# A change to a kernel

A Trainium2 kernel in Tile. Each change is traced through the code before it is run; then its result is given, and at the end why.

## The inputs

From the reference program:

~~~python
D_MODEL = 1024
BATCH = 1
SEQ = 2048
DEPTH = 1
CHUNK = 64
QBLOCK = 128
EPS = 1e-6
NEG_INF = -1e30
DA_HEADS = 4
DA_QK_DIM = 64
DA_V_DIM = 128
DA_WIDTH = DA_HEADS * DA_V_DIM
GDN_HEADS = 4
GDN_K_DIM = 128
GDN_V_DIM = 128
GDN_WIDTH = GDN_HEADS * GDN_V_DIM
CONV_K = 4
GDN_CONV_DIM = 2 * GDN_HEADS * GDN_K_DIM + GDN_HEADS * GDN_V_DIM
N_BRANCH = 2
N_GROUPS = 4
EXPERTS_PER_GROUP = 8
N_EXPERTS = N_GROUPS * EXPERTS_PER_GROUP
TOP_K = 2
D_EXPERT = 512
MOE_BLOCK = 128
IN_SPLITS = [DA_HEADS * 2 * DA_QK_DIM, DA_HEADS * 2 * DA_QK_DIM, DA_HEADS * DA_V_DIM,
             GDN_HEADS * GDN_K_DIM, GDN_HEADS * GDN_K_DIM, GDN_HEADS * GDN_V_DIM, GDN_HEADS * GDN_V_DIM,
             GDN_HEADS, GDN_HEADS, N_BRANCH * D_MODEL]
D_IN = sum(IN_SPLITS)
kernel_name = 'hybrid_diffattn_gdn_hmoe_adaln'
~~~

The reference program's inputs, by name, type and shape:

~~~text
x: float32 [1, 2048, 1024]
c: float32 [1, 1024]
w_ada: float32 [1, 1024, 6144]
b_ada: float32 [1, 6144]
norm1_gain: float32 [1, 1024]
w_in: float32 [1, 1024, 5640]
da_q_norm: float32 [1, 64]
da_k_norm: float32 [1, 64]
da_lambda_q1: float32 [1, 64]
da_lambda_k1: float32 [1, 64]
da_lambda_q2: float32 [1, 64]
da_lambda_k2: float32 [1, 64]
da_out_norm: float32 [1, 128]
gdn_conv: float32 [1, 4, 1536]
gdn_a_log: float32 [1, 4]
gdn_dt_bias: float32 [1, 4]
gdn_out_norm: float32 [1, 128]
w_branch_a: float32 [1, 512, 1024]
w_branch_b: float32 [1, 512, 1024]
w_out: float32 [1, 1024, 1024]
norm2_gain: float32 [1, 1024]
w_group: float32 [1, 1024, 4]
b_group: float32 [1, 4]
w_router: float32 [1, 1024, 32]
b_router: float32 [1, 32]
w1: float32 [1, 32, 1024, 512]
w3: float32 [1, 32, 1024, 512]
w2: float32 [1, 32, 512, 1024]
~~~

## The kernel

This version passes the check below. Parts that the changes do not touch are left out, as marked.

~~~python
import math
from contextlib import ExitStack
import concourse.bass as bass
import concourse.tile as tile
from concourse import mybir
from concourse.masks import make_identity
F32 = mybir.dt.float32
F32R = mybir.dt.float32r
I32 = mybir.dt.int32
U32 = mybir.dt.uint32
AF = mybir.ActivationFunctionType
ALU = mybir.AluOpType
# ... lines 13 to 16 left out
S = 2048
D = 1024
NT = S // P
KT = D // P
NS = 4
TS = S // NS
# ... lines 23 to 30 left out
NLO, NHI, NRAW = 12, 12, 11
NBLK = NEXP + N2 + N3
SLABS = [3, 0, 1, 2]
# ... lines 34 to 69 left out
class K:
# ... lines 71 to 130 left out
    def phase1(self):
# ... lines 132 to 143 left out
        with ExitStack() as ctx:
            E = ctx.enter_context
# ... lines 146 to 159 left out
            wp = st.enter_context(tc.tile_pool(name="wp", bufs=1, reuse_waits="tile"))
            ax = ExitStack()
            wk = ax.enter_context(tc.tile_pool(name="ada", bufs=1, reuse_waits="tile"))
# ... lines 163 to 206 left out
            wk = st.enter_context(tc.tile_pool(name="wk", bufs=2, reuse_waits="tile"))
            hh = [hp.tile([P, KT, TS], F32R, name=f"hh{s}") for s in range(NS)]
            hl = [hp.tile([P, KT, TS], F32R, name=f"hl{s}") for s in range(NS)]
# ... lines 210 to 224 left out
            def load_w(c0, n=512):
                his, los = [], []
                for k in range(KT):
                    raw = wp.tile([P, 512], F32, tag="raw", name=f"raw{c0}_{k}", bufs=2)
                    nc.sync.dma_start(raw[:, :n], I["w_in"][0, k * P:(k + 1) * P, c0:c0 + n])
                    hi = wp.tile([P, 512], F32R, tag="whi", name=f"whi{c0}_{k}", bufs=9)
                    lo = wp.tile([P, 512], F32R, tag="wlo", name=f"wlo{c0}_{k}", bufs=9)
                    nc.scalar.copy(hi[:, :n], raw[:, :n])
                    nc.vector.tensor_tensor(out=lo[:, :n], in0=raw[:, :n], in1=hi[:, :n].bitcast(F32), op=ALU.subtract)
# ... lines 234 to 331 left out
            def gdn_unit(which, w, h, s, ct):
# ... lines 333 to 338 left out
                nc.scalar.copy(u[:, 4 + s * TS:4 + (s + 1) * TS], pt)
                cv = wk.tile([P, TS], F32, tag="e0", name=f"cv{which}{h}{s}")
                b0 = 1 + s * TS
                nc.vector.tensor_scalar(out=cv, in0=u[:, b0:b0 + TS], scalar1=cw[:, ct:ct + 1], scalar2=None,
                                        op0=ALU.mult)
                for j in range(1, 4):
                    nc.vector.scalar_tensor_tensor(out=cv, in0=u[:, b0 + j:b0 + j + TS],
                                                   scalar=cw[:, j * 12 + ct:j * 12 + ct + 1], in1=cv,
                                                   op0=ALU.mult, op1=ALU.add)
                e = wk.tile([P, TS], F32, tag="e1", name=f"ce{which}{h}{s}")
# ... lines 349 to 369 left out
                if which != "q":
                    nc.scalar.dma_start(
                        d[f"g{which}_tok"][s * TS:(s + 1) * TS, h * P:(h + 1) * P]
                        .rearrange("(a p) b -> p a b", p=P),
                        tok.rearrange("p (a b) -> p a b", b=P))
                if which != "v":
# ... lines 376 to 381 left out
                    nc.scalar.dma_start(d[f"g{which}T"][h, :, s * TS:(s + 1) * TS], o)
# ... lines 383 to 399 left out
            def units():
# ... lines 401 to 410 left out
                for which, ct, nx in (("k", 4, 1536), ("q", 0, 2560), ("v", 8, None)):
                    w = wn
                    for h in range(H):
                        if h == 2:
                            wn = load_w(nx) if nx else load_w8()
                        for s in range(NS):
                            yield gdn_unit(which, w, h, s, ct + h)
                for s in range(NS):
# ... lines 419 to 422 left out
    def gates_and_gdn(self, ctx, sm, ps, hxp, hh, hl):
        tc, nc, I, d = self.tc, self.nc, self.i, self.d
        V, A, G, PE = nc.vector, nc.scalar, nc.gpsimd, nc.tensor
        E = ctx.enter_context
# ... lines 427 to 433 left out
        wk = E(tc.tile_pool(name="wg", bufs=2, reuse_waits="tile"))
        GB = 1
        psg = lambda name: ps.tile([P, 512], F32, tag="tp", name=name, bufs=3)
        def load_g(cc):
# ... lines 438 to 440 left out
            for q in range(2):
                raw = wk.tile([P, 4, P], F32, tag="graw", name=f"graw{cc}{q}")
                nc.sync.dma_start(raw, I["w_in"][0, q * 512:(q + 1) * 512, c0:c0 + P].rearrange("(k p) c -> p k c", p=P))
                sl = slice(q * 4, q * 4 + 4)
                A.copy(hi[:, sl, :], raw)
                V.tensor_tensor(out=lo[:, sl, :], in0=raw, in1=hi[:, sl, :].bitcast(F32), op=ALU.subtract)
            return hi, lo
        def gate_unit(w, cc, s):
# ... lines 449 to 455 left out
            e = wk.tile([P, TS], F32, tag="gt", name=f"gt{s}{cc}")
            A.activation(e, pt, AF.Tanh, scale=0.5)
            nc.scalar.dma_start(d["gate"][cc // KT, cc % KT, :, s * TS:(s + 1) * TS], e)
# ... lines 459 to 667 left out
        def units():
# ... lines 669 to 672 left out
            for cc in range(2 * KT):
                wp, w = w, wn
                for s in range(NS):
# ... lines 676 to 689 left out
    def merge_setup(self, ctx, ps):
        tc, nc, I, d = self.tc, self.nc, self.i, self.d
        V, A, G, PE = nc.vector, nc.scalar, nc.gpsimd, nc.tensor
        d["mg"] = self.dram("mg", (KT, P, S))
        c = ctx.enter_context(tc.tile_pool(name="mp", bufs=2, reuse_waits="tile"))
        self.mg, ot, wab = {}, {}, {}
        def load_o(s, n, h):
            hi = c.tile([P, TS], F32R, tag="oh", name=f"h{n}{s}{h}", bufs=NOT)
            lo = c.tile([P, TS], F32R, tag="ol", name=f"l{n}{s}{h}", bufs=NOT)
            raw = lo.bitcast(F32)
            nc.sync.dma_start(raw, d[n][h, :, s * TS:(s + 1) * TS])
            A.copy(hi, raw)
            (V if s == NS - 1 else G).tensor_tensor(out=lo, in0=raw, in1=hi.bitcast(F32), op=ALU.subtract)
            ot[n, s, h] = hi, lo
        def load_wab(s, c_):
            r = []
            for j, n in enumerate(("w_branch_a", "w_branch_b")):
                hi = c.tile([P, H, P], F32R, tag=f"wh{j}", name=f"wh{n}{s}{c_}")
                lo = c.tile([P, H, P], F32R, tag=f"wl{j}", name=f"wl{n}{s}{c_}")
                raw = c.tile([P, H, P], F32, tag="rab", name=f"rw{n}{s}{c_}")
                nc.sync.dma_start(raw, I[n][0].rearrange("(h k) c -> k h c", h=H)[:, :, c_ * P:(c_ + 1) * P])
                A.copy(hi, raw)
                G.tensor_tensor(out=lo, in0=raw, in1=hi.bitcast(F32), op=ALU.subtract)
                r.append((hi, lo))
            wab[s, c_] = r
        def merge(s, c_, pool=None, ps=ps, yb=1):
            w = wab.pop((s, c_)) if (s, c_) in wab else (load_wab(s, c_), wab.pop((s, c_)))[1]
            cn = (s, c_ + 1) if c_ + 1 < KT else (s + 1, 0)
            if cn[0] < NS:
                load_wab(*cn)
            gt = []
            for j in range(2):
                g = c.tile([P, TS], F32, tag=f"g{j}", name=f"g{j}{s}{c_}")
                nc.sync.dma_start(g, d["gate"][j, c_, :, s * TS:(s + 1) * TS])
# ... lines 724 to 737 left out
            if pool is None:
                nc.sync.dma_start(d["mg"][c_, :, s * TS:(s + 1) * TS], gt[0])
            else:
                hi = pool.tile([P, TS], F32R, tag="mh", name=f"mh{s}{c_}")
                lo = pool.tile([P, TS], F32R, tag="ml", name=f"ml{s}{c_}")
                A.copy(hi, gt[0])
                V.tensor_tensor(out=lo, in0=gt[0], in1=hi.bitcast(F32), op=ALU.subtract)
                self.mg[s, c_] = hi, lo
        self.load_o, self.load_wab, self.merge = load_o, load_wab, merge
    def phase2(self, cm):
# ... lines 748 to 750 left out
        with ExitStack() as ctx:
            E = ctx.enter_context
# ... lines 753 to 782 left out
            def kv_tiles(p, h, n):
                Kt, Vt = [None] * n, [None] * n
                for s in list(range(1, n)) + [0]:
                    Kt[s] = ah.tile([P, 2, TS], F32R, tag="K" if s else "Kz", bufs=4 if s else 2, name=f"K{p}{h}{s}")
                    Vt[s] = ah.tile([P, 4, P], F32, tag="V" if s else "Vz", bufs=4 if s else 2, name=f"V{p}{h}{s}")
                kv[p, h] = Kt, Vt
            def kv_load(p, h, n):
# ... lines 790 to 793 left out
                for s in range(n):
                    sl = slice(s * TS, (s + 1) * TS)
# ... lines 796 to 799 left out
            def q_load(h, s):
                qd = ah.tile([P, 2, TS], F32R, tag="qd", bufs=NQ, name=f"qd{h}{s}")
                ql = ah.tile([P, 2, TS], F32R, tag="ql", bufs=NQ, name=f"ql{h}{s}")
                sl = slice(s * TS, (s + 1) * TS)
# ... lines 804 to 812 left out
            def att(p, h, qt, sp_pool, w):
# ... lines 814 to 878 left out
                oT = at.tile([P, TS], F32, tag="oT", name=f"aoT{h}_{s}", bufs=1)
                A.activation(oT, tp, AF.Copy, scale=gn)
                nc.sync.dma_start(d["oTA"][h, :, s * TS:(s + 1) * TS], oT)
# ... lines 882 to 885 left out
            def units():
# ... lines 887 to 897 left out
                for i, (p, h, qt) in enumerate(todo):
                    wn = TS * (p + 2)
# ... lines 900 to 902 left out
                        spx, w = ExitStack(), wn
                        sp_pool = spx.enter_context(tc.tile_pool(name=f"sp{p}", bufs=NSP[p], reuse_waits="tile",
                                                                 side="right" if p else "left"))
                        if p == 1:
                            self.merge_setup(cm, psm)
                    if hi_ < len(heads) and (p, h) != todo[i - 1][:2]:
                        pn, hn = heads[hi_]
                        kv_load(pn, hn, pn + 2)
                        hi_ += 1
                    for pn, hn, qn in todo[i + 1:i + QA]:
                        if (hn, qn // 4) not in qs:
                            q_load(hn, qn // 4)
                    yield att(p, h, qt, sp_pool, w)
                    for it in AFTER.get(i, ()):
                        if isinstance(it, str):
                            loads(int(it[0]), it[1:])
                        else:
                            yield self.merge(*it)
                for c_ in range(KT - TAIL, KT):
                    yield self.merge(2, c_)
                self.spx = spx
            pipeline(units())
            loads(3, "oTB")
            loads(3, "oTA")
            self.spx.close()
    def phase3(self, cm):
        tc, nc, I, d = self.tc, self.nc, self.i, self.d
        V, A, G, PE = nc.vector, nc.scalar, nc.gpsimd, nc.tensor
        d["h2"] = self.dram("h2", (S, D))
        L = self.L = self.rp.tile([P, NT, 36], F32, name="logits")
        out, mg = self.out, self.mg
        with ExitStack() as ctx:
            E = ctx.enter_context
            c = E(tc.tile_pool(name="c3", bufs=1, side="right", reuse_waits="tile"))
            mr = E(tc.tile_pool(name="mr3", bufs=8, side="right", reuse_waits="tile"))
            woh = c.tile([P, KT, D], F32R, name="woh")
            wol = c.tile([P, KT, D], F32R, name="wol")
            rx = ExitStack()
            rw = rx.enter_context(tc.tile_pool(name="rw3", bufs=2, side="right", reuse_waits="tile"))
            def load_wo(k):
                raw = rw.tile([P, D], F32, tag="rwo", name=f"rwo{k}")
                nc.sync.dma_start(raw, I["w_out"][0, k * P:(k + 1) * P, :])
                A.copy(woh[:, k, :], raw)
                V.tensor_tensor(out=wol[:, k, :], in0=raw, in1=woh[:, k, :].bitcast(F32), op=ALU.subtract)
            def first():
                for c_ in range(KT):
                    load_wo(c_)
                    yield self.merge(NS - 1, c_, mr, py, 2)
            py = rx.enter_context(tc.tile_pool(name="py3", bufs=2, space=PSUM, reuse_waits="tile"))
            pipeline(first())
            rx.close()
            cm.close()
            ps = E(tc.tile_pool(name="ps3", bufs=2, space=PSUM, reuse_waits="tile"))
            c = E(tc.tile_pool(name="r3", bufs=1, reuse_waits="tile"))
            wk = E(tc.tile_pool(name="wk3", bufs=2, reuse_waits="tile"))
            ml = E(tc.tile_pool(name="ml3", bufs=8, reuse_waits="tile"))
            sm = E(tc.tile_pool(name="sm3", bufs=2, reuse_waits="tile"))
            wr = c.tile([P, KT, 72], F32R, name="wr")
            br = c.tile([P, 36], F32, name="br")
            gate1, S2, G2 = (c.tile([P, D], F32, name=n) for n in ("gate1", "S2", "G2"))
            def rows():
                for t, j in ((gate1, 2), (G2, 4), (S2, 3)):
                    nc.sync.dma_start(t, d["mods"][j - 2].partition_broadcast(P))
                    b = wk.tile([P, D], F32, tag="x", name=f"b{j}")
                    nc.sync.dma_start(b, I["b_ada"][0, j * D:(j + 1) * D].partition_broadcast(P))
                    G.tensor_tensor(out=t, in0=t, in1=b, op=ALU.add)
                b = wk.tile([P, D], F32, tag="x", name="bn2")
                nc.sync.dma_start(b, I["norm2_gain"][0].partition_broadcast(P))
                V.scalar_tensor_tensor(out=G2, in0=G2, scalar=1.0, in1=b, op0=ALU.add, op1=ALU.mult)
                rr = wk.tile([P, KT, 36], F32, tag="x", name="rr")
                nc.sync.dma_start(rr[:, :, 0:4], I["w_group"][0].rearrange("(k p) n -> p k n", p=P))
                nc.sync.dma_start(rr[:, :, 4:36], I["w_router"][0].rearrange("(k p) n -> p k n", p=P))
                A.copy(wr[:, :, 0:36], rr)
                V.tensor_tensor(out=wr[:, :, 36:72], in0=rr, in1=wr[:, :, 0:36].bitcast(F32), op=ALU.subtract)
                nc.sync.dma_start(br[:, 0:4], I["b_group"][0].partition_broadcast(P))
                nc.sync.dma_start(br[:, 4:36], I["b_router"][0].partition_broadcast(P))
                zr = wk.tile([P, D], F32, tag="x", name="zr")
                G.memset(zr, 0.0)
                nc.sync.dma_start(out[S:S + P, :], zr)
            def load_mg(s, pool, ks):
# ... lines 983 to 993 stand in the diff
                x = wk.tile([P, D], F32, tag="x", name=f"x{t}")
                nc.sync.dma_start(x, I["x"][0, t * P:(t + 1) * P, :])
                pp = []
                for hf in range(2):
                    p = ps.tile([P, 512], F32, tag="mx", name=f"mx{t}{hf}", bufs=3)
                    cs = slice(hf * 512, (hf + 1) * 512)
                    for k in range(KT):
                        hi, lo = (a[:, j * P:(j + 1) * P] for a in mg[s, k])
                        PE.matmul(p, hi, woh[:, k, cs], start=(k == 0), stop=False)
                        PE.matmul(p, hi, wol[:, k, cs], start=False, stop=False)
                        PE.matmul(p, lo, woh[:, k, cs], start=False, stop=(k == KT - 1))
                    pp.append(p)
                yield 1
                h2 = wk.tile([P, D], F32, tag="h2", name=f"h2{t}")
                ss = sm.tile([P, 2], F32, tag="ss", name=f"ss{t}")
                for hf in range(2):
                    cs = slice(hf * 512, (hf + 1) * 512)
                    V.tensor_tensor(out=h2[:, cs], in0=pp[hf], in1=gate1[:, cs], op=ALU.mult)
                    G.tensor_tensor(out=x[:, cs], in0=x[:, cs], in1=h2[:, cs], op=ALU.add)
                    A.activation(h2[:, cs], x[:, cs], AF.Square, accum_out=ss[:, hf:hf + 1])
                nc.scalar.dma_start(out[t * P:(t + 1) * P, :], x)
                V.tensor_tensor(out=ss[:, 0:1], in0=ss[:, 0:1], in1=ss[:, 1:2], op=ALU.add)
                V.tensor_scalar(out=ss[:, 0:1], in0=ss[:, 0:1], scalar1=1.0 / D, scalar2=EPS, op0=ALU.mult, op1=ALU.add)
                r = self.rsqrt(sm, ss[:, 0:1], 1, "m")
                V.scalar_tensor_tensor(out=h2, in0=x, scalar=r, in1=G2, op0=ALU.mult, op1=ALU.mult)
                V.tensor_tensor(out=h2, in0=h2, in1=S2, op=ALU.add)
                nc.scalar.dma_start(d["h2"][t * P:(t + 1) * P, :], h2)
                yield 1
                if j == 0:
                    lg[s] = ps.tile([P, 512], F32, tag="lg", name=f"lg{s}", bufs=1)
                js = slice(j * P, (j + 1) * P)
                hT = []
                for g in range(2):
                    tp = ps.tile([P, 512], F32, tag="tp", name=f"t3{t}{g}", bufs=2)
                    for k in range(4):
                        PE.transpose(tp[:, k * P:(k + 1) * P], h2[:, (g * 4 + k) * P:(g * 4 + k + 1) * P], self.ident)
                    hi = wk.tile([P, 512], F32R, tag="hT", name=f"hT{t}{g}", bufs=4)
                    lo = wk.tile([P, 512], F32R, tag="hTl", name=f"hTl{t}{g}", bufs=4)
                    A.copy(hi, tp)
                    V.tensor_tensor(out=lo, in0=tp, in1=hi.bitcast(F32), op=ALU.subtract)
                    hT += [hi, lo]
                yield 1
                for k in range(KT):
                    for n in range(2):
                        PE.matmul(lg[s][0:72, js], wr[:, k, :], hT[k // 4 * 2 + n][:, k % 4 * P:(k % 4 + 1) * P],
                                  start=(k + n == 0), stop=(k == KT - 1 and n == 1))
                if j == 3:
                    lT = wk.tile([72, 512], F32, tag="lT", name=f"lT{s}", bufs=1)
                    A.copy(lT, lg[s][0:72, :])
                    yield 1
                    tp = ps.tile([P, 512], F32, tag="tp", name=f"tl{s}", bufs=2)
                    for k in range(4):
                        PE.transpose(tp[:, k * 72:(k + 1) * 72], lT[:, k * P:(k + 1) * P], self.ident[0:72, 0:72])
                    t4 = tp[:, 0:288].rearrange("p (a b) -> p a b", b=72)
                    Ls = L[:, i - 3:i + 1, :]
                    V.tensor_tensor(out=Ls, in0=t4[:, :, 0:36], in1=br.unsqueeze(1).to_broadcast([P, 4, 36]), op=ALU.add)
                    V.tensor_tensor(out=Ls, in0=Ls, in1=t4[:, :, 36:72], op=ALU.add)
                    self.route_a(sm, i - 3, i + 1)
            def units():
                rows()
# ... lines 1054 to 1061 stand in the diff
        c = self.rp = ctx.enter_context(self.tc.tile_pool(name="route", bufs=1, reuse_waits="tile"))
        G, V = nc.gpsimd, nc.vector
        self.io = c.tile([P, 128], F32, name="io")
        G.iota(self.io, pattern=[[1, 128]], base=0, channel_multiplier=0, allow_small_or_imprecise_dtypes=True)
        self.dsc = c.tile([P, 8], F32, name="dsc")
        G.iota(self.dsc, pattern=[[-1, 8]], base=8, channel_multiplier=0, allow_small_or_imprecise_dtypes=True)
        self.tok = c.tile([P, NT], F32, name="tok")
        for i, sl in enumerate(SLABS):
            G.iota(self.tok[:, 4 * i:4 * i + 4], pattern=[[P, 4]], base=1 + sl * TS, channel_multiplier=1,
                   allow_small_or_imprecise_dtypes=True)
        self.ecol = c.tile([P, 1], F32, name="ecol")
        G.iota(self.ecol, pattern=[[0, 1]], base=0, channel_multiplier=1, allow_small_or_imprecise_dtypes=True)
        self.j128 = c.tile([P, NT], F32, name="j128")
        G.iota(self.j128, pattern=[[P, NT]], base=0, channel_multiplier=0, allow_small_or_imprecise_dtypes=True)
        self.dummy = c.tile([P, 1], F32, name="dummy")
        G.iota(self.dummy, pattern=[[0, 1]], base=S, channel_multiplier=1, allow_small_or_imprecise_dtypes=True)
        self.nsp = 0
        self.su = c.tile([P, P], F32R, name="su")
        G.affine_select(out=self.su, in_=self.ones, pattern=[[1, P]], base=0, channel_multiplier=-1,
                        compare_op=ALU.is_gt, fill=0.0)
        self.gw = c.tile([P, 2, NT], F32, name="gw")
        self.route_masks(c)
    def route_masks(self, pool):
        n = [P, NT, NEXP]
        self.oh = [pool.tile(n, F32, name=f"oh{i}") for i in range(2)]
        self.mk = pool.tile(n, F32R, name="mk")
        self.cum = pool.tile([P, NT + 1, NEXP], F32R, name="cum")
        self.nc.vector.memset(self.cum[:, 0, :].bitcast(F32), 0.0)
    def first(self, sm, x, n, tg):
        V = self.nc.vector
        sh = list(x.shape)
        up = lambda a: a.unsqueeze(len(sh) - 1).to_broadcast(sh)
        w = self.dsc[:, 8 - n:8].unsqueeze(1)
        if len(sh) == 4:
            w = w.unsqueeze(1)
        m = sm.tile(sh[:-1], F32, tag=tg + "m", name=tg + "m")
        V.reduce_max(m, x, axis=AX.X)
        o = sm.tile(sh, F32, tag=tg + "o", name=tg + "o")
        V.tensor_tensor(out=o, in0=x, in1=up(m), op=ALU.is_equal)
        V.tensor_tensor(out=o, in0=o, in1=w.to_broadcast(sh), op=ALU.mult)
        f = sm.tile(sh[:-1], F32, tag=tg + "f", name=tg + "f")
        V.reduce_max(f, o, axis=AX.X)
        V.tensor_tensor(out=o, in0=o, in1=up(f), op=ALU.is_equal)
        return o, m
    def route_a(self, sm, t0, t1):
        nc = self.nc
        V, A = nc.vector, nc.scalar
        n = t1 - t0
        L = self.L[:, t0:t1, :]
        gm = sm.tile([P, n], F32, tag="gm", name="gm")
        V.reduce_max(gm, L[:, :, 0:4], axis=AX.X)
        ge = sm.tile([P, n, 4], F32, tag="ge", name="ge")
        V.tensor_tensor(out=ge, in0=L[:, :, 0:4], in1=gm.unsqueeze(2).to_broadcast([P, n, 4]), op=ALU.subtract)
        A.activation(ge, ge, AF.Exp)
        V.reduce_sum(gm, ge, axis=AX.X)
        V.reciprocal(gm, gm)
        V.tensor_tensor(out=ge, in0=ge, in1=gm.unsqueeze(2).to_broadcast([P, n, 4]), op=ALU.mult)
        og, gp = self.first(sm, ge, 4, "rg")
        el = L[:, :, 4:36].rearrange("p t (g e) -> p t g e", g=4)
        o1, m1 = self.first(sm, el, 8, "r1")
        e2 = sm.tile([P, n, 4, 8], F32, tag="e2", name="e2")
        V.scalar_tensor_tensor(out=e2, in0=o1, scalar=-3e38, in1=el, op0=ALU.mult, op1=ALU.add)
        o2, m2 = self.first(sm, e2, 8, "r2")
        gs = slice(t0, t1)
        v4 = lambda a: a[:, gs, :].rearrange("p t (g e) -> p t g e", g=4)
        for o, dst in zip((o1, o2), self.oh):
            V.tensor_tensor(out=v4(dst), in0=og.unsqueeze(3).to_broadcast([P, n, 4, 8]), in1=o, op=ALU.mult)
        V.tensor_tensor(out=self.mk[:, gs, :], in0=self.oh[0][:, gs, :], in1=self.oh[1][:, gs, :], op=ALU.add)
        for t in range(t0, t1):
            V.tensor_tensor(out=self.cum[:, t + 1, :], in0=self.cum[:, t, :].bitcast(F32),
                            in1=self.mk[:, t, :].bitcast(F32), op=ALU.add)
        V.tensor_tensor(out=m2, in0=m2, in1=m1, op=ALU.subtract)
        A.activation(m2, m2, AF.Exp)
        V.tensor_tensor(out=m2, in0=m2, in1=og, op=ALU.mult)
        dn = sm.tile([P, n], F32, tag="dn", name="dn")
        V.reduce_sum(gm, m2, axis=AX.X)
        V.tensor_scalar(out=dn, in0=gm, scalar1=1.0, scalar2=None, op0=ALU.add)
        V.reciprocal(dn, dn)
        V.tensor_tensor(out=self.gw[:, 0, gs], in0=dn, in1=gp, op=ALU.mult)
        V.tensor_tensor(out=self.gw[:, 1, gs], in0=self.gw[:, 0, gs], in1=gm, op=ALU.mult)
# ... lines 1142 to 1214 left out
        lo, cl = self.slo, self.scl = ft
# ... lines 1216 to 1249 left out
            ow = wp.tile([P, 8, 2, NBLK], F32R, tag="lo", name=f"ow{g}", bufs=NLO)
# ... lines 1251 to 1265 left out
        lo = self.slo[:, g // 2, 8 * (g % 2):8 * (g % 2) + 8]
# ... lines 1267 to 1289 left out
    def phase5(self):
# ... lines 1291 to 1293 left out
        with ExitStack() as ctx:
            E = ctx.enter_context
# ... lines 1296 to 1298 left out
            wp = E(tc.tile_pool(name="wp5", bufs=2, reuse_waits="tile"))
            wk = E(tc.tile_pool(name="wk5", bufs=2, reuse_waits="tile"))
# ... lines 1301 to 1314 left out
            def block(w, gi, si, wt, nm):
# ... lines 1316 to 1350 left out
                for hf in range(2):
                    cs = slice(hf * 512, (hf + 1) * 512)
                    py = ps.tile([P, 512], F32, tag="y", name=f"py{nm}{hf}", bufs=2)
                    for k in range(4):
                        ks = slice(k * P, (k + 1) * P)
                        for q in range(2):
                            PE.matmul(py, dh[:, ks], w["w2", k][q][:, cs], start=(k == 0 and q == 0), stop=False)
                        PE.matmul(py, dl[:, ks], w["w2", k][0][:, cs], start=False, stop=(k == 3))
# ... lines 1359 to 1399 left out
    def split(self, wp, r, n, j, src, nm):
# ... lines 1401 to 1403 left out
        for q in range(2):
            k0, m = j * kn + q * (kn // 2), kn // 2
            lo = wp.tile([P, 1024], F32R, tag="lo", name=f"lo{n}{j}{q}{nm}", bufs=NLO)
            hi = wp.tile([P, 1024], F32R, tag="hi", name=f"hi{n}{j}{q}{nm}", bufs=NHI)
            raw = wp.tile([P, 1024], F32, tag="raw", name=f"raw{n}{j}{q}{nm}", bufs=NRAW)
            nc.sync.dma_start(raw.rearrange("p (k f) -> p k f", k=m), src[:, k0:k0 + m, :])
            nc.scalar.copy(hi, raw)
            (nc.gpsimd if self.nsp % 6 == 5 else nc.vector).tensor_tensor(out=lo, in0=raw, in1=hi.bitcast(F32), op=ALU.subtract)
# ... lines 1412 to 1444 left out
~~~

## The check

Each version is built for the chip and then run in the instruction-level simulator with its race detector on. The run must end, and the outputs must be finite and agree with the reference within bounds. A version can fail by a data race, a semaphore race, a deadlock, NaN or inf, wrong values, a read of memory that it has not written, or a refusal by the build. The simulator fills memory that was never written with NaN and refuses most reads of bytes that still belong to an earlier tile. Tile gives a tile its slot at its first write; tiles of one tag take their slots in the order in which the code first writes them, while other ready work may be reordered; a deadlock over slots is found when the kernel is built.

## Change 1, to the kernel above

~~~diff
--- before.py
+++ after.py
@@ -983,11 +983,14 @@
                 for k in ks:
                     hi = pool.tile([P, TS], F32R, tag="mh", name=f"mh{s}{k}")
                     lo = pool.tile([P, TS], F32R, tag="ml", name=f"ml{s}{k}")
+                    nc.sync.dma_start(lo.bitcast(F32), d["mg"][k, :, s * TS:(s + 1) * TS])
+                    mg[s, k] = hi, lo
+                yield 1
+                for k in ks:
+                    hi, lo = mg[s, k]
                     raw = lo.bitcast(F32)
-                    nc.sync.dma_start(raw, d["mg"][k, :, s * TS:(s + 1) * TS])
                     A.copy(hi, raw)
                     V.tensor_tensor(out=lo, in0=raw, in1=hi.bitcast(F32), op=ALU.subtract)
-                    mg[s, k] = hi, lo
             lg = {}
             def outp(i, s, j):
                 t = s * 4 + j
@@ -1054,8 +1057,8 @@
                 for n, s in enumerate(SLABS):
                     for j in range(4):
                         yield outp(4 * n + j, s, j)
-                        if n + 1 < NS:
-                            load_mg(SLABS[n + 1], ml if n % 2 == 0 else mr, (2 * j, 2 * j + 1))
+                        if n + 1 < NS and j < 3:
+                            yield load_mg(SLABS[n + 1], ml if n % 2 == 0 else mr, range(3 * j, min(3 * j + 3, KT)))
             pipeline(units())
     def route_consts(self, ctx):
         nc = self.nc
~~~

### Trace

1. The diff by hunk.
 - Hunk 1, first half: `load_mg` now creates `hi` and `lo` per k, issues the `d["mg"]` DMA into `lo.bitcast(F32)`, records `mg[s, k]`, then does `yield 1`. It touches tags "mh"/"ml" in pool `ml` or `mr`.
 - Hunk 1, second half: after the yield, a loop over the same `ks` fetches the pair, copies `hi` on ScalarE and subtracts into `lo` on VectorE.
 - Hunk 2: `load_mg` becomes a unit yielded to `pipeline`, for j = 0, 1, 2 only, with ranges of three k instead of pairs.

2. Is every k loaded? j=0 gives range(0,3), j=1 gives range(3,6), and j=2 gives range(6, min(9, 8)) = 6, 7. That is eight k, each once. A `range` can be walked twice, so the second loop sees the same k. Since `load_mg` is now a generator, an unyielded call would do nothing; its only printed call is the new `yield load_mg(...)`.

3. Could `outp` read `mg[s, k]` before its `hi` is written? `outp` reads the pair before its first yield, in `PE.matmul(p, hi, woh[:, k, cs], ...)`. For n=0 the units run: outp(0,3,0), load 0-2, outp(1,3,1), load 3-5, outp(2,3,2), load 6-7, outp(3,3,3), outp(4,0,0). The tightest pair is load 6-7: its second half must be emitted before outp(4,0,0) begins, with exactly one unit between. The body of `pipeline` is left out. If each new unit advances every live unit by one step, the second half falls in the step of outp(3,3,3), whichever unit goes first within that step. The order then closes with one whole unit to spare.

4. Does the rest of the printed code fit that reading? `outp` holds `x` in two buffers, written before the first yield and read after it, and "mx" has three buffers at two per unit. Those counts suit neighbours one step apart. It is supporting evidence, not proof; this remains the unseen part.

5. Slots. Slab 3's pairs were written into `mr` by `merge`, eight per tag. At n=0, slab 0 goes into the eight fresh slots of `ml`. At n=1, slab 1 goes into `mr`: its first load follows outp(4,0,0), so the last reader of slab 3, outp(3,3,3)'s first step, is already emitted. At n=2, slab 2 goes into `ml`, after outp(8,1,0), hence after the slab 0 reads of outp(7,0,3). At n=3 there is no load. Is there a wait cycle? For its slot, the DMA into a reused `lo` waits for earlier matmuls, and those need nothing from later `x` loads on the sync queue. It closes.

6. `hi` gets its slot at `A.copy(hi, raw)`, one step later than `lo`. The tags are separate, so their ages need not match. Within "mh", writes still run in order k = 0 to 7, because loads are two units apart and each second half comes before the next load's second half.

7. Data on `lo`: the DMA writes it, ScalarE reads it, then VectorE reads it and writes it in place. These are accesses to one tile, which Tile orders. `hi, lo = mg[s, k]` binds the tiles themselves, and `lo` is rewritten as F32R by the subtract before any matmul. No operand changes its dtype, engine or memory.

8. The extra units shift the `outp` steps against each other. With j=0 to 3 at ticks 0, 2, 4, 6, logits matmuls fall at 3, 5, 7, 9, and the `lT` copy at 9 follows all four. The next slab's j=0 starts at 7 and writes its logits at 10, after that copy, so the single "lg" buffer frees in order. Each column group opens and closes within one step, so a `start` clearing the bank's bits (the Trainium skill's PSUM page: bits, not data) interrupts no open sum.

9. Other tags: "h2", "hT" and "tp" now see neighbours two ticks apart in n=0 to 2, which lowers pressure, and the former one-tick spacing at slab borders and in n=3. `route_a` for slab n runs at tick 10, still before the next slab's, so the `cum` chain keeps its order.

10. DRAM: slabs 0 to 2 of `d["mg"]` are written by phase 2 merges emitted earlier. The read's slice is unchanged.

11. Weighing: no fault follows from the printed lines. The riskiest new access is the read of slab 0's k = 6, 7 `hi` by outp(4,0,0); `if n + 1 < NS and j < 3` closes it by leaving outp(3,3,3) between. The residue is the unseen `pipeline`. The forecast is a pass.

Verdict before the run: it passes the check (chance of passing: 91 in 100).

### Result

The version passed the check.

## Why change 1 passed

A near version read memory that it had not written, or went out of bounds:

~~~text
RuntimeError: Attempt to read data for sbuf tensor mh06_19274 (id: 2738) accessed memory that's potentially conflicting with
  - whw_branch_b36_18672 (line 707, 
~~~

From that version to this one:

~~~diff
--- before.py
+++ after.py
@@ -1058,6 +1058,6 @@
                     for j in range(4):
                         yield outp(4 * n + j, s, j)
-                        if n + 1 < NS:
-                            yield load_mg(SLABS[n + 1], ml if n % 2 == 0 else mr, (2 * j, 2 * j + 1))
+                        if n + 1 < NS and j < 3:
+                            yield load_mg(SLABS[n + 1], ml if n % 2 == 0 else mr, range(3 * j, min(3 * j + 3, KT)))
             pipeline(units())
     def route_consts(self, ctx):
~~~

The tightest place is slab 0's k = 6, 7. `outp(4,0,0)` multiplies with `mg[s, k]` before its own first `yield 1`, while `A.copy(hi, raw)` for those k sits after `load_mg`'s `yield 1`.

In the near version the pairs `(2 * j, 2 * j + 1)` put k = 6, 7 in the unit yielded after `outp(3,3,3)`, directly before `outp(4,0,0)`. The message names a read of `mh06`, the `hi` of slab 0, k = 6, whose bytes still conflict with `whw_branch_b36`, a weight tile of the closed merge pool. So the matmul was issued before the copy that first writes `hi`. `mg[s, k] = hi, lo` existed already, so Python found the pair. Likely, `pipeline` runs a starting unit ahead of, or without, the preceding unit's second step; its body is not printed.

With `j < 3` and `range(3 * j, min(3 * j + 3, KT))` the loads are 0-2, 3-5 and 6-7, the last yielded after `outp(2,3,2)`. `outp(3,3,3)` then stands between, and the pass shows that the second half is emitted before `outp(4,0,0)` reads. The deciding rule, from the code and the message: a tile's write must be issued before its first read, since a recorded handle orders nothing.

On a chip. No chip run of this version is shown, and a pass in the simulator leaves that open.

The trace in hindsight. The forecast was right. Step 3 decided it: it placed load 6-7 with one unit between it and `outp(4,0,0)` and required its second half to come first, the very order that the near version broke. One remark in step 3 is too generous: "with one whole unit to spare". The near version shows that the one unit between is needed, so none is spare. The recount agrees: ranges 0-2, 3-5, 6-7; logits at ticks 3, 5, 7, 9; the next slab's first logits at 10. Steps 3, 6, 8 and 9 rest on the left-out `pipeline` advancing each unit one step per new unit, for which step 4 had supporting evidence only. The pass settles that doubt for this order in the simulator: one unit between is enough. The message adds that zero units between is not.

To carry over. When a load helper becomes a pipelined unit with a yield between its DMA and the write that makes a tile readable, count the units between its last load and the first reader; a recorded handle does not show that the tile has been written.
